# A change to a kernel

A Trainium2 kernel in raw Bass. Each change is traced through the code before it is run; then its result is given, and at the end why.

## The inputs

From the reference program:

~~~python
D_MODEL = 1024
BATCH = 1
SEQ = 512
DEPTH = 2
MEM_LEN = 256
MIX_W = D_MODEL
GROUP_W = MIX_W // 4
N_FOX_HEADS = 4
N_SB_HEADS = 4
N_MLA_HEADS = 4
N_MEM_HEADS = 4
HEAD_DIM = GROUP_W // 4
MLA_Q_RANK = 256
MLA_KV_RANK = 128
MLA_NOPE = HEAD_DIM
MLA_ROPE = 32
MLA_V = GROUP_W // N_MLA_HEADS
ROPE_THETA = 10000.0
BLOCK_Q = 128
LN_EPS = 1e-5
RMS_EPS = 1e-6
FOX_FORGET_BIAS_INIT = 3.0
DEEPNORM_ALPHA = (2 * DEPTH) ** 0.25
DEEPNORM_BETA = (8 * DEPTH) ** -0.25
SPLIT_SIZES = (GROUP_W, GROUP_W, GROUP_W, N_FOX_HEADS,
               GROUP_W, GROUP_W, GROUP_W,
               MLA_Q_RANK, MLA_KV_RANK, MLA_ROPE,
               GROUP_W,
               MIX_W)
IN_COLS = sum(SPLIT_SIZES)
GRID_W = 64
CTX_LEN = 256
HEAD_DIM_2 = 64
A_Q_HEADS = 8
A_KV_HEADS = 2
A_GROUP = A_Q_HEADS // A_KV_HEADS
A_WINDOW = 128
A_BLOCK = 128
B_HEADS = 4
NA_ROWS = 8
NA_COLS = 16
C_CHANNELS = 256
C_CONV_WIDTH = 31
A_Q_W = A_Q_HEADS * HEAD_DIM_2
A_KV_W = A_KV_HEADS * HEAD_DIM_2
def setup_inputs(seed=0):
    out = dict(first_inputs(seed))
    for name, value in second_inputs(seed + 1).items():
        if name != "x":
            out[name + "_2"] = value
    return out
def setup_inputs(seed=0):
    import zlib
    import numpy as np
    out = dict(_drawn_inputs(seed))
    spreads = {}
    factors = {'mem': 3.756,
     'ln_in_g': 2.74,
     'ln_in_b': 2.899,
     'mem_ln_g': 8.0,
     'mem_ln_b': 8.0,
     'b_forget': 64.0,
     'mla_q_norm_g': 8.0,
     'w_mla_q_up': 2.838,
     'mla_kv_norm_g': 8.0,
     'w_mem_kv': 3.435,
     'ctx_2': 200.0,
     'b_mod_2': 8.0,
     'a_sink_2': 195.213,
     'nat_bias_2': 64.0,
     'conv_b_2': 8.0,
     'conv_ln_g_2': 8.0,
     'conv_ln_b_2': 44.87,
     'c_ctx_2': 4.021}
    for name, (base, spread) in spreads.items():
        noise = np.random.default_rng([zlib.crc32(name.encode()), seed]).standard_normal(out[name].shape)
        drawn = base * np.exp(spread * noise) if base else spread * noise
        out[name] = jnp.asarray(drawn.astype(out[name].dtype))
    for name, factor in factors.items():
        out[name] = (out[name] * factor).astype(out[name].dtype)
    return out
~~~

## The kernel

This version passes the check below. Parts that the changes do not touch are left out, as marked.

~~~python
from contextlib import ExitStack
import numpy as np
import concourse.bass as bass
from concourse import mybir
F32 = mybir.dt.float32
BF16 = mybir.dt.bfloat16
I32 = mybir.dt.int32
U32 = mybir.dt.uint32
ALU = mybir.AluOpType
ACT = mybir.ActivationFunctionType
AX = mybir.AxisListType.X
P = 128
D = 1024
KD = D // P
SEQ = 512
NT = SEQ // P
CTX = 256
NC = CTX // P
DEPTH = 2
HEADS = 4
HD = 64
ROPE = 32
MLA_QK = HD + ROPE
# ... lines 24 to 31 left out
KROWS = 96
# ... lines 33 to 35 left out
CAP = 2 * SEQ // EXPERTS
CAP_C = 2 * CTX // EXPERTS
# ... lines 38 to 42 left out
O_AQ, O_AK, O_AV, O_BQ, O_BK, O_BV, O_C = 0, 512, 640, 768, 1024, 1280, 1536
# ... lines 44 to 50 left out
V_CLNG = V_CONVB + DEPTH * 2
# ... lines 52 to 82 left out
    half = ROPE // 2
# ... lines 84 to 102 left out
def build_program(nc, a, known, banks, sem_names):
    counts, marks, places, sems = {}, {}, {}, {}
    frozen = [False]
    with ExitStack() as ctx:
# ... lines 107 to 112 left out
        def done(name, event=None, by=1):
            if not frozen[0]:
                counts[name] = counts.get(name, 0) + by
                marks[(name, event)] = counts[name]
            return sem(name), by
        def at(name, event=None):
            return sem(name), known.get((name, event), 1)
# ... lines 120 to 132 left out
        qz = sb("qz", [P, HEADS, SEQ])
        kz = sb("kz", [P, HEADS, SEQ])
        probs_v = sb("probs_v", [P, 4 * 640 + NT * 256])
        probs = probs_v[:, 0:4 * 640]
# ... lines 137 to 181 left out
        QC = work[:, 5184:6208].rearrange("p (a n) -> p a n", a=HEADS)
        KC = work[:, 6208:7744].rearrange("p (a n) -> p a n", a=6)
# ... lines 184 to 206 left out
        ps = ctx.enter_context(nc.psum_tensor("ps", [P, 8, 512], F32))
# ... lines 208 to 217 left out
        def bank_of(job):
            return banks.get(("job", job), 6)
# ... lines 220 to 238 left out
        def load_slot(eng, key, src):
# ... lines 240 to 244 left out
            elif n >= RING:
                eng.wait_ge(*at(*banks.get(("last", slot_keys[n - RING]), ("job_done", None))))
# ... lines 247 to 250 left out
        def slot(pe, key):
            s, n = banks.get(("slot", key), (0, 16))
# ... lines 253 to 263 left out
        def units_of(ph):
            kind, l, part = ph
            n = NC if kind in ("ca", "cb") else NT
            return [(ph, t, hh) for t in range(n) for hh in range(HEADS)]
        def keys_of(u):
            (kind, l, part), t, hh = u
            if kind in ("fox", "mla"):
                return t + 1
            if kind in ("mem", "ca", "cb"):
                return NC
            if kind == "wa":
                return (2 if t in (0, NT - 1) else 3) + NC
            return NT + NC
        seq = {}
        def all_phases():
# ... lines 279 to 281 left out
            for l in range(DEPTH):
                for part in range(2):
                    out += [("wa", l, part)] + ([("ca", l, part)] if l == 0 else [])
                out += [("nb", l, 0)] + ([("cb", l, 0)] if l == 0 else [])
# ... lines 286 to 292 left out
        def has_sink(u):
            return u[0][0] in ("wa", "ca")
        def sink_col(u):
            (kind, l, part), t, hh = u
            c = V_SINK + 8 * l + 4 * part + hh
            return vec[:, c:c + 1]
        def chunks_of(u):
            n = keys_of(u)
# ... lines 301 to 305 left out
        def ring_col(first):
            return lambda u: col[:, first + seq[u] % UC:first + 1 + seq[u] % UC]
        nmax, rsum, rinv, esink, rmax = (ring_col(60 + UC * k) for k in range(5))
        def wide(ph):
            return ph[0] in ("wa", "nb")
        def joined(ph):
            kind, l, part = ph
            after = {"wa": "ca", "nb": "cb"}.get(kind) if l == 0 else None
            return units_of(ph) + (units_of((after, l, part)) if after else [])
        def lag_of(ph):
# ... lines 316 to 321 stand in the diff
            o = (seq[u] % n) * w
            return o, o + keys_of(u) * P
        def before(u, span):
            a0, a1 = span(u)
            for n in range(seq[u] - 1, max(seq[u] - 9, -1), -1):
                b0, b1 = span(by_seq[n])
                if a0 < b1 and b0 < a1:
                    return by_seq[n]
            return None
        def s_psum(u):
            return psflat[:, slice(*score_span(u))]
        def p_sbuf(u):
            return probs[:, slice(*probs_span(u))]
        def pair_job(u):
            return ("pv", u[0], u[1], u[2] // 2)
        def mix_out(u):
            (kind, l, part), t, hh = u
            chunk = {"fox": 0, "mla": 4, "mem": 6, "wa": 2 * part, "ca": 2 * part, "nb": 4, "cb": 4}[kind] + hh // 2
            dst = mixcT if kind in ("ca", "cb") else mixT
            return dst[:, chunk, t * P:(t + 1) * P]
        def pe_t_job(pe, job, slot_key, rhs, n, last=True):
# ... lines 343 to 349 left out
        def pe_n_job(pe, job, slot_key, lhs, tiles, last=True):
            w = slot(pe, slot_key)
            b = open_job(pe, job)
            for t in range(tiles):
                for k in range(KD):
                    mm = nc.tensor.matmul(ps[:, b, t * P:(t + 1) * P], lhs[:, k, t * P:(t + 1) * P], w[:, k, :],
                                          start=(k == 0), stop=(k == KD - 1))
            mm.then_inc(*done("job_done", job))
            if last:
                last_use(slot_key, job)
        def pe_scores(pe, u):
            (kind, l, part), t, hh = u
            w = before(u, score_span)
# ... lines 363 to 387 stand in the diff
            mm.then_inc(*done("scores", u))
        def v_block(u, j):
            (kind, l, part), t, hh = u
            if kind in ("fox", "mla", "mem"):
                return v[:, j, hh * HD:(hh + 1) * HD]
            if kind == "ca":
                return VC[:, j, part * HD:(part + 1) * HD]
            if kind == "cb":
                return VC[:, j, P + hh * HD:P + (hh + 1) * HD]
            if kind == "nb":
                return v[:, j, hh * HD:(hh + 1) * HD] if j < NT else VC[:, j - NT, P + hh * HD:P + (hh + 1) * HD]
            j0, j1 = max(t - 1, 0), min(t + 1, NT - 1)
            w = j1 - j0 + 1
            return v[:, j0 + j, part * HD:(part + 1) * HD] if j < w else VC[:, j - w, part * HD:(part + 1) * HD]
# ... lines 402 to 411 left out
        def pe_pv(pe, u):
# ... lines 413 to 417 left out
            n = keys_of(u)
            for j in range(n):
                for e, w in enumerate(pair):
                    mm = nc.tensor.matmul(ps[e * HD:(e + 1) * HD, b, 0:P], v_block(w, j),
# ... lines 422 to 439 left out
        def pe_stick(pe, l):
            for n in range(4 * HEADS + 2):
                if n < 4 * HEADS:
# ... lines 443 to 446 left out
                    nc.tensor.matmul(ps[:, n % 4, 0:w], kz[0:KROWS, hh, i * P:(i + 1) * P], qz[0:KROWS, hh, i * P:SEQ],
                                     start=True, stop=True).then_inc(*done("sb_logits", (l, n)))
                if n >= 2:
# ... lines 450 to 459 left out
                    if i == 0 and hh % 2:
# ... lines 461 to 463 left out
                        for j in range(4):
                            for e in range(2):
                                mm = nc.tensor.matmul(ps[e * HD:(e + 1) * HD, b, j * P:SEQ],
                                                      v[:, j, (hh - 1 + e) * HD:(hh + e) * HD],
# ... lines 468 to 585 left out
        def second_block_slots(l):
            def s(name, o, n):
                return [(w1(2 + l, name, c), w_cols(a["w_in_2"], l, o + c * P)) for c in range(n)]
            aq = s("aq", O_AQ, 4)
# ... lines 590 to 592 left out
        def pe_first_block(pe, l):
# ... lines 594 to 625 left out
            pe.wait_ge(*at("zero_rows", ("sb", l)))
# ... lines 627 to 677 left out
            for c in range(2):
                pe_t_job(pe, ("memk", l, c), w1(l, "mk", c), hcT, CTX)
            for c in range(2):
                pe_n_job(pe, ("memv", l, c), w1(l, "mv", c), hcT, NC)
            pe.wait_ge(*emptied(("memk", l, 1)))
            pe.wait_ge(*emptied(("memv", l, 1)))
            pe.wait_ge(*at("zero_rows", ("mem", l)))
# ... lines 685 to 688 left out
            st = ("first", l)
# ... lines 690 to 704 left out
        def pe_conv_stat(pe, l, r, name):
            n = (SEQ, CTX)[r]
# ... lines 707 to 713 left out
        def pe_second_block(pe, l):
            ht = (hT, hcT)
            def q_job(c):
                pe_t_job(pe, ("aq", l, c, 0), w1(2 + l, "aq", c), hT, SEQ, last=l > 0)
                pe_rope2(pe, l, "aq", c)
                if l == 0:
                    pe_t_job(pe, ("aq", l, c, 1), w1(2 + l, "aq", c), hcT, CTX)
            def conv_in(r):
                for name in ("a", "g"):
                    for c in range(2):
                        pe_t_job(pe, (name, l, c, r), w1(2 + l, name, c), ht[r], (SEQ, CTX)[r],
# ... lines 725 to 731 left out
            for t in range(NT, NT + NC):
                pe_head(pe, ("pre", l), t)
            wide_jobs()
            pe.wait_ge(*emptied(("turn", ("pre", l), NT + NC - 1, 1)))
            if l == 0:
                conv_in(1)
            for r in (0, 1):
                pe_n_job(pe, ("av", l, 0, r), w1(2 + l, "av", 0), ht[r], (NT, NC)[r], last=r == 1)
            for c in range(2):
                pe_t_job(pe, ("bk", l, c, 1), w1(2 + l, "bk", c), hcT, CTX, last=False)
            for c in range(2):
                pe_n_job(pe, ("bv", l, c, 1), w1(2 + l, "bv", c), hcT, NC, last=False)
# ... lines 744 to 749 left out
            pe_t_job(pe, ("ak", l, 0, 1), w1(2 + l, "ak", 0), hcT, CTX)
            for r in streams(l, "aq"):
                for c in range(2):
                    pe_t_job(pe, ("aq", l, c, r), w1(2 + l, "aq", c), ht[r], (SEQ, CTX)[r],
                             last=r == streams(l, "aq")[-1])
            if l > 0:
                pe_conv_stat(pe, l, 0, "cmean")
            pe_rope2(pe, l, "aq", 0)
            if l > 0:
                pe_conv_stat(pe, l, 0, "cvar")
            pe_rope2(pe, l, "aq", 1)
            for part in range(2):
                if part == 1:
                    wide_jobs()
                    if l == 0:
                        pe_conv_stat(pe, l, 1, "cmean")
                    q_job(2)
# ... lines 767 to 774 stand in the diff
                narrow_jobs(pe)
                pe_softmax(pe, ("wa", l, part))
            wide_jobs()
            for c in range(2):
                pe_t_job(pe, ("bk", l, c, 0), w1(2 + l, "bk", c), hT, SEQ)
            for c in range(2):
                pe_n_job(pe, ("bv", l, c, 0), w1(2 + l, "bv", c), hT, NT)
            for c in range(2):
                for r in streams(l, "bq"):
                    pe_t_job(pe, ("bq", l, c, r), w1(2 + l, "bq", c), ht[r], (SEQ, CTX)[r], last=r == streams(l, "bq")[-1])
# ... lines 785 to 790 left out
            lastu = ("cb", l, 0) if l == 0 else ("nb", l, 0)
            pe.wait_ge(*emptied(("pv", lastu, (NC if l == 0 else NT) - 1, 1)))
            st = ("mixer", l)
            tiles = list(range(NT + NC)) if l == 0 else list(range(NT))
# ... lines 795 to 819 left out
        pairs = ([ring[:, 2 * c:2 * c + 2, :].rearrange("p a b -> p (a b)") for c in range(RING // 2)]
                 + [mixT[:, 4 * c:4 * c + 4, :].rearrange("p a b -> p (a b)") for c in range(2)]
                 + [mixcT[:, :, :].rearrange("p a b -> p (a b)"), probs_v[:, 4 * 640 - D:4 * 640 + D]]
                 + [t[:, :, :].rearrange("p a b -> p (a b)") for t in (qz, kz)]
# ... lines 824 to 838 left out
        def slot_landed(l, m, e, odd, k):
            s = slot_of(l, m, odd, k)
            first = banks.get(("moe_slot", l, s), 0) + 16
            if taken_twice(l, m, k):
                return sem(f"slot{s}"), 8 * e + (first - 8 * odd)
            return sem(f"slot{s}"), 16 * e + first
# ... lines 845 to 851 left out
        def rounds(eng, body, first=1, last=EXPERTS - 1):
            for e in range(first):
                body(e)
            with eng.Fori(first, last) as i:
# ... lines 856 to 858 left out
        def pairs_of_rounds(eng, body, first=2, last=EXPERTS - 2):
            for e in range(first):
                body(e, e % 2)
            with eng.Fori(first, last, 2) as i:
# ... lines 863 to 994 left out
        def experts_act(act, l):
            rows = CAP + (CAP_C if l == 0 else 0)
            G, U, GC, UC, Y, YC = expert_banks(l)
            def modulate(e):
                act.wait_ge(*nth("xs_turned0", l, e))
                for c in range(4):
                    for r in range(2 if l == 0 else 1):
                        o, n = ((0, CAP), (CAP, CAP_C))[r]
                        ins = nc.scalar.activation(xsT[:, c, o:o + n], xs_bank(0, c, rows)[:, o:o + n],
                                                   ACT.Identity, bias=modp[:, l, 0, c, r:r + 1],
                                                   scale=modp[:, l, 1, c, r:r + 1])
# ... lines 1006 to 1040 left out
        def experts_dve(dve, l):
# ... lines 1042 to 1095 left out
            def body(e):
# ... lines 1097 to 1107 left out
                dst = hidT.rearrange("p (a j) t -> p j a t", a=2)[:, :, :, 0:CAP]
                src = ps[:, U, :].rearrange("p (j a t) -> p j a t", j=4, a=2)
                ins = nc.vector.tensor_copy(dst, src)
                if l == 0:
                    dve.wait_ge(*nth("hid_c_turned", l, e))
                    dst = hidT.rearrange("p (a j) t -> p j a t", a=4)[:, :, :, CAP:CAP + CAP_C]
# ... lines 1114 to 1129 left out
        def experts_pool(pool, l, load_rows):
            rows = CAP + (CAP_C if l == 0 else 0)
            src = a["x_norm"][l]
            dst = a["y_moe"][l]
# ... lines 1134 to 1173 left out
        def at_last_store(l):
            return sem("x_norm_stored"), known.get(("x_norm_stored_all", l), 16)
# ... lines 1176 to 1191 left out
        def dve_norm_scale(dve, event, src, dst, rows=None, final=None):
# ... lines 1193 to 1202 left out
        def dve_norm(dve, event, src, dst, rows=None, final=None):
# ... lines 1204 to 1209 left out
        def act_root(act, event, eps):
# ... lines 1211 to 1216 left out
            nc.scalar.activation(col[:, 44 + k:45 + k], col[:, 46 + k:47 + k], ACT.Exp,
                                 scale=-0.5).then_inc(*done("rstd", event))
# ... lines 1219 to 1236 left out
            if t == (0 if kind == "first" else mixer_tiles(l)[0]):
# ... lines 1238 to 1246 left out
                dve.wait_ge(*at("dve_step", ("res", job[1], mixer_tiles(l)[mixer_tiles(l).index(t) - 1], 1)))
# ... lines 1248 to 1263 left out
        def dve_head_free(dve, st, t):
            seen = xt_users[0]
            if len(seen) >= 2:
                pst, pt = seen[-2]
                dve.wait_ge(*at("job_done", ("turn", pst, pt, 1)))
                if pst[0] == "route":
                    dve.wait_ge(sem("x_norm_stored"), known.get(("x_norm_stored", pst, pt), 16))
            seen.append((st, t))
        xt_users = [[]]
        def act_head(act, st, t, root=True):
# ... lines 1274 to 1276 left out
            for half in range(2):
# ... lines 1278 to 1282 left out
                if kind == "plain":
                    dst = hcT if ctile(t) else hT
                    ins = nc.scalar.activation(dst[:, 4 * half:4 * half + 4, ts], src, ACT.Copy)
                else:
# ... lines 1287 to 1291 left out
                    for c in range(4):
                        cc = 4 * half + c
                        if kind == "pre":
                            dst = (hcT if ctile(t) else hT)[:, cc, ts]
                        else:
                            dst = h2t[:, t % 2, cc, :]
                        ins = nc.scalar.activation(dst, src[:, c, :], ACT.Identity, bias=modc[:, l, o + cc, r:r + 1],
                                                   scale=modc[:, l, o + 8 + cc, r:r + 1])
# ... lines 1300 to 1306 left out
        def act_affinities(act, st, t):
            job = ("affT", st, t)
            act.wait_ge(*at("job_done", job))
            nc.scalar.activation(affT[:, t * P:(t + 1) * P], ps[0:EXPERTS, bank_of(job), 0:P],
                                 ACT.Copy).then_inc(*done("evac_act", job))
# ... lines 1312 to 1322 left out
        def dve_topk(dve, l, r):
            o, n, s0, cap = ((0, SEQ, 0, CAP), (SEQ, CTX, CAP, CAP_C))[r]
            dve.wait_ge(*at("evac_act", ("affT", ("route", l), (NT, NT + NC)[r] - 1)))
# ... lines 1326 to 1362 left out
        def dve_moe_out(dve, l):
# ... lines 1364 to 1366 left out
            def begin(t):
                if t == 0:
                    dve.wait_ge(sem("rows_landed"), rows_landed(st))
                dve.wait_ge(*combined(l, EXPERTS - 1, NT + NC - 1 if ctile(t) else t))
# ... lines 1371 to 1383 left out
            def end(t):
# ... lines 1385 to 1402 left out
        def act_moe_out(act, l):
            st, nx = ("experts", l), ("pre", l + 1)
            tiles = list(range(NT + NC)) if l == 0 else list(range(NT))
# ... lines 1406 to 1414 left out
        def dve_softmax(dve, ph, scale_mix, between=None):
# ... lines 1416 to 1431 left out
                    nc.vector.tensor_reduce(rmax(u), s_psum(u), AX, ALU.max).then_inc(*done("dve_step", ("mx", u)))
# ... lines 1433 to 1440 left out
                    nc.vector.tensor_tensor(rmax(u), rsum(u), esink(u), ALU.add).then_inc(*done("dve_step", ("su", u)))
# ... lines 1442 to 1447 left out
            def leave(u):
                job = pair_job(u)
                dve.wait_ge(*at("job_done", job))
                src = ps[:, bank_of(job), 0:P]
                dst = mix_out(u)
                if scale_mix:
                    ins = nc.vector.tensor_tensor(dst, dst, src, ALU.mult)
                else:
                    ins = nc.vector.tensor_copy(dst, src)
# ... lines 1457 to 1469 left out
        def act_softmax(act, ph):
            us = joined(ph)
            def expo(u):
                n = seq[u]
                act.wait_ge(*at("nmax", u))
                w = before(u, probs_span)
# ... lines 1476 to 1481 left out
            def copy(u):
                n = seq[u]
                for c, blocks in enumerate(chunks_of(u)):
# ... lines 1485 to 1489 left out
                    nc.scalar.activation(probsT[:, n % 2, blocks[0]:blocks[-1] + 1, :],
                                         ps[:, 4 + m % 2, 0:len(blocks) * P].rearrange("p (b q) -> p b q", q=P),
                                         ACT.Copy).then_inc(*done("probsT_ready", (u, c)))
# ... lines 1493 to 1495 left out
                    copy(us[i - lag])
                if i < len(us):
                    expo(us[i])
                if mods_at(ph, i, 1):
                    act_mod(act, mods_at(ph, i, 1))
        def act_heads(act, name, l, c, r, dst, scale=1.0, heads=True):
# ... lines 1502 to 1510 stand in the diff
            nc.scalar.activation(dst, ps[:, bank_of(job), 0:tiles * P].rearrange("p (t n) -> p t n", t=tiles),
                                 ACT.Copy).then_inc(*done("evac_act", job))
        def act_mod(act, lj):
            job = ("mod",) + lj
            act.wait_ge(*at("job_done", job))
            nc.scalar.activation(modrow[:, :], ps[:, bank_of(job), 0:P], ACT.Copy).then_inc(*done("evac_act", job))
        def dve_mod(dve, lj):
# ... lines 1518 to 1520 left out
            src = ps[:, bank_of(job), 0:P].rearrange("p (q x) -> p q x", q=4)
            for r in range(2):
                o = V_BMOD + 48 * l + 4 * j
                dst = modc[:, l, 4 * j:4 * j + 4, r]
                ins = nc.vector.tensor_tensor(dst, src[:, :, r], vec[:, o:o + 4], ALU.add)
# ... lines 1526 to 1530 left out
        def act_gate_rows(act, l, which):
            for r in range(2 if l == 0 else 1):
                for half in range(2):
                    job = ("grow", l, which, r, half)
                    act.wait_ge(*at("job_done", job))
                    nc.scalar.activation(grow[:, r, half * 512:(half + 1) * 512], ps[:, bank_of(job), :],
                                         ACT.Copy).then_inc(*done("evac_act", job))
        def act_first_block(act, l):
            for c in range(8):
                job = ("gate", l, c)
                act.wait_ge(*at("job_done", job))
                nc.scalar.activation(mixT[:, c, :], ps[:, bank_of(job), :], ACT.Silu).then_inc(*done("evac_act", job))
# ... lines 1543 to 1547 left out
            b = bank_of(job)
# ... lines 1549 to 1551 left out
            nc.scalar.activation(kr[HD:P, :], ps[HD:P, b, :], ACT.Copy).then_inc(*done("evac_act", job))
# ... lines 1553 to 1555 left out
            nc.scalar.activation(fls[0:HEADS, 0, :], fls[0:HEADS, 0, :], ACT.Exp, scale=-1.0).then_inc(*done("act_step", ("f1", l)))
            act.wait_ge(*at("act_step", ("f1", l)))
            nc.scalar.activation(fls[0:HEADS, 0, :], fls[0:HEADS, 0, :], ACT.Ln, bias=one_col[0:HEADS]).then_inc(*done("f_log", l))
            for c in range(2):
                act_heads(act, "fq", l, c, None, qz, HD ** -0.5)
            for c in range(2):
                act_heads(act, "fk", l, c, None, kz)
# ... lines 1563 to 1565 left out
            for c in range(2):
                act_heads(act, "sq", l, c, None, qz, HD ** -0.5)
            for c in range(2):
                act_heads(act, "sk", l, c, None, kz)
# ... lines 1570 to 1574 left out
            nc.scalar.activation(ckvT, ps[:, bank_of(job), :], ACT.Copy).then_inc(*done("evac_act", job))
            for c in range(2):
                job = ("cq", l, c)
                act.wait_ge(*at("job_done", job))
                nc.scalar.activation(cqT[:, c, :], ps[:, bank_of(job), :], ACT.Copy).then_inc(*done("evac_act", job))
            for i, (job, r) in enumerate(((("kvsum", l), KVR), (("qsum", l), QR))):
                act.wait_ge(*at("job_done", job))
                nc.scalar.activation(rms[:, i, :], ps[:, bank_of(job), :], ACT.Ln, scale=1.0 / r,
                                     bias=col[:, 51:52]).then_inc(*done("evac_act", job))
                act.wait_ge(*at("evac_act", job))
                nc.scalar.activation(rms[:, i, :], rms[:, i, :], ACT.Exp, scale=-0.5).then_inc(*done("rms_inverse", job))
            for hh in range(HEADS):
                job = ("mk", l, hh)
                act.wait_ge(*at("job_done", job))
                nc.scalar.activation(kz[0:HD, hh, :], ps[0:HD, bank_of(job), :], ACT.Copy).then_inc(*done("evac_act", job))
            for half in range(2):
                job = ("mv", l, half)
                act.wait_ge(*at("job_done", job))
                nc.scalar.activation(v[:, 2 * half:2 * half + 2, :], ps[:, bank_of(job), :].rearrange("p (t n) -> p t n", t=2),
                                     ACT.Copy).then_inc(*done("evac_act", job))
            for hh in range(HEADS):
                job = ("mqu", l, hh)
                act.wait_ge(*at("job_done", job))
                nc.scalar.activation(qz[:, hh, :], ps[:, bank_of(job), :], ACT.Copy,
                                     scale=MLA_QK ** -0.5).then_inc(*done("evac_act", job))
# ... lines 1600 to 1602 left out
            for c in range(2):
                act_heads(act, "mq", l, c, None, qz, HD ** -0.5)
            for c in range(2):
                act_heads(act, "memk", l, c, None, kz)
            for c in range(2):
                act_values(act, ("memv", l, c), v[:, 0:NC, c * P:(c + 1) * P], NC)
# ... lines 1609 to 1617 left out
        def act_stick(act, l):
            def softplus(n):
# ... lines 1620 to 1627 left out
                nc.scalar.activation(t, t, ACT.Exp, scale=-1.0).then_inc(*done("act_step", ("s1", l, n)))
# ... lines 1629 to 1678 left out
        def dve_first_block(dve, l):
# ... lines 1680 to 1698 left out
                nc.vector.tensor_tensor(rope_t[R, :], cst(C_SIN, SEQ, B), x[B], ALU.mult).then_inc(*done("dve_step", ("rs", l, name)))
                nc.vector.tensor_tensor(x[R], x[R], cst(C_COS, SEQ, R), ALU.mult).then_inc(*done("dve_step", ("rc", l, name)))
# ... lines 1701 to 1718 left out
            for hh in range(HEADS):
                rotate(hh, ("mqu", l, hh), qz[:, hh, :])
# ... lines 1721 to 1724 left out
            st = ("first", l)
# ... lines 1726 to 1734 left out
        def act_conv_in(act, l):
            if l > 0:
                act.wait_ge(*at("dve_step", ("b", (("experts", l - 1), NT + NC - 1))))
            for c in range(2):
                job = ("a", l, c, 0)
                act.wait_ge(*at("job_done", job))
                nc.scalar.activation(hp[:, c, HALO:HALO + SEQ], ps[:, bank_of(job), :], ACT.Copy).then_inc(*done("evac_act", job))
            for c in range(2):
                job = ("g", l, c, 0)
                act.wait_ge(*at("job_done", job))
                nc.scalar.activation((glu, csd)[c], ps[:, bank_of(job), :], ACT.Sigmoid).then_inc(*done("evac_act", job))
        def dve_gated_unit(dve, l, r):
            n, src = ((SEQ, hp), (CTX, hpc))[r]
# ... lines 1748 to 1753 left out
        def dve_taps(dve, l, r, taps):
            n, src = ((SEQ, hp), (CTX, hpc))[r]
# ... lines 1756 to 1771 left out
        def dve_conv_centre(dve, l, r):
            n = (SEQ, CTX)[r]
            job = ("cmean", l, r)
            dve.wait_ge(*at("job_done", job))
            for c in range(2):
                ins = nc.vector.scalar_tensor_tensor(acc[:, c, 0:n], ps[:, bank_of(job), 0:n], -1.0 / 256, acc[:, c, 0:n],
# ... lines 1778 to 1781 left out
        def dve_conv_scale(dve, l, r):
            n = (SEQ, CTX)[r]
# ... lines 1784 to 1787 left out
        def act_conv_root(act, l, r):
            n = (SEQ, CTX)[r]
            job = ("cvar", l, r)
            act.wait_ge(*at("job_done", job))
            nc.scalar.activation(csd[:, 0:n], ps[:, bank_of(job), 0:n], ACT.Ln, scale=1.0 / 256,
                                 bias=col[:, 51:52]).then_inc(*done("evac_act", job))
            act.wait_ge(*at("evac_act", job))
            nc.scalar.activation(csd[:, 0:n], csd[:, 0:n], ACT.Exp, scale=-0.5).then_inc(*done("conv_inverse", (l, r)))
        def act_conv_out(act, l, r):
            n = (SEQ, CTX)[r]
            act.wait_ge(*at("conv_normed", (l, r)))
            dst = (mixT, mixcT)[r]
            for c in range(2):
                ins = nc.scalar.activation(dst[:, 6 + c, 0:n], acc[:, c, 0:n], ACT.Silu,
                                           scale=vec[:, V_CLNG + 2 * l + c:V_CLNG + 2 * l + c + 1],
                                           bias=vec[:, V_CLNB + 2 * l + c:V_CLNB + 2 * l + c + 1])
            ins.then_inc(*done("conv_out", (l, r)))
        def act_rope_in(act, l, name, c):
            job = (name, l, c, 0)
            act.wait_ge(*at("job_done", job))
            prev = {("aq", 0): ("ak", 0)}.get((name, c), (name, c - 1))
            if name == "aq":
# ... lines 1810 to 1815 stand in the diff
            nc.vector.tensor_tensor(rot_t[:, :], axial[:, SEQ:2 * SEQ], ps[:, bank_of(job), :],
                                    ALU.mult).then_inc(*done("evac_dve", job))
            nc.vector.tensor_tensor(rt1, rt1, axial[:, 0:SEQ], ALU.mult).then_inc(*done("dve_step", ("ro", l, name, c)))
            dve.wait_ge(*at("evac_dve", job))
            dve.wait_ge(*at("dve_step", ("ro", l, name, c)))
            dst = qz if name == "aq" else kz
            for e in range(2):
                R = slice(e * HD, (e + 1) * HD)
                ins = nc.vector.tensor_tensor(dst[0:HD, 2 * (c % 2) + e, :], rt1[R, :], rot_t[R, :], ALU.add)
            ins.then_inc(*done("roped", (l, name, c)))
            dve.wait_ge(*at("roped", (l, name, c)))
        axial = const[:, C_COS:C_COS + 2 * SEQ]
        def act_second_block(act, l):
            def q_job(c):
                act_rope_in(act, l, "aq", c)
                if l == 0:
                    act_heads(act, "aq", l, c, 1, QC, HD ** -0.5)
            act_conv_in(act, l)
            for t in range(NT, NT + NC):
# ... lines 1835 to 1838 left out
            act_values(act, ("av", l, 0, 1), VC[:, :, 0:P], NC)
            for c in range(2):
                act_ctx_keys(act, l, ("bk", l, c, 1), 2 + 2 * c)
            for c in range(2):
                act_values(act, ("bv", l, c, 1), VC[:, :, P + c * P:P + (c + 1) * P], NC)
# ... lines 1844 to 1848 left out
            if l == 0:
                act_conv_out(act, l, 0)
                act_rope_in(act, l, "aq", 0)
                for c in range(2):
                    act_heads(act, "aq", l, c, 1, QC, HD ** -0.5)
            else:
                act_rope_in(act, l, "aq", 0)
                act_conv_root(act, l, 0)
# ... lines 1857 to 1862 stand in the diff
                    if l == 0:
                        act_conv_root(act, l, 1)
                    q_job(3)
                    if l == 0:
# ... lines 1867 to 1872 stand in the diff
            for c in range(2):
                act_values(act, ("bv", l, c, 0), v[:, :, c * P:(c + 1) * P], NT)
            for c in range(2):
                for r in streams(l, "bq"):
                    act_heads(act, "bq", l, c, r, (qz, QC)[r], HD ** -0.5)
            act_softmax(act, ("nb", l, 0))
            act_gate_rows(act, l, 0)
            st = ("mixer", l)
            tiles = list(range(NT + NC)) if l == 0 else list(range(NT))
# ... lines 1882 to 1894 left out
        def act_conv_in_ctx(act, l):
            for c in range(2):
                job = ("a", l, c, 1)
                act.wait_ge(*at("job_done", job))
                nc.scalar.activation(hpc[:, c, HALO:HALO + CTX], ps[:, bank_of(job), 0:CTX], ACT.Copy).then_inc(*done("evac_act", job))
            for c in range(2):
                job = ("g", l, c, 1)
                act.wait_ge(*at("job_done", job))
                nc.scalar.activation(gluc[:, c, :], ps[:, bank_of(job), 0:CTX], ACT.Sigmoid).then_inc(*done("evac_act", job))
        mixcf = mixcT[:, :, :].rearrange("p a b -> p (a b)")
        hpc = mixcf[:, 0:2 * (CTX + 2 * HALO)].rearrange("p (c n) -> p c n", c=2)
        gluc = mixcf[:, 576:1088].rearrange("p (c n) -> p c n", c=2)
# ... lines 1907 to 1913 stand in the diff
                dve.wait_ge(sem("axial_landed"), 16)
            dve_gated_unit(dve, l, 0)
            dve_taps(dve, l, 0, range(TAPS))
            early = 16
            def context_taps(i):
                dve_taps(dve, l, 1, range(early + i, min(early + i + 1, TAPS)))
            if l == 0:
# ... lines 1921 to 1926 left out
                dve_rope(dve, l, "aq", 0)
                dve_rope(dve, l, "aq", 1)
            else:
                dve_rope(dve, l, "ak", 0)
                dve_conv_centre(dve, l, 0)
                dve_rope(dve, l, "aq", 0)
                dve_conv_scale(dve, l, 0)
                dve_rope(dve, l, "aq", 1)
            for part in range(2):
                if part == 1:
                    if l == 0:
                        dve_conv_centre(dve, l, 1)
                    dve_rope(dve, l, "aq", 2)
                    if l == 0:
                        dve_conv_scale(dve, l, 1)
                    dve_rope(dve, l, "aq", 3)
                dve_softmax(dve, ("wa", l, part), False, context_taps if l == 0 and part == 0 else None)
            dve_softmax(dve, ("nb", l, 0), False)
            st = ("mixer", l)
            tiles = list(range(NT + NC)) if l == 0 else list(range(NT))
# ... lines 1947 to 1951 left out
            staggered(mixer_tiles(l), [(residual, 0), (lambda t: dve_route(dve, ("route", l), t), 2),
                                       (lambda t: t == NT + NC - 1 and dve_topk(dve, l, 1), 4)])
# ... lines 1954 to 1999 left out
        def _(dve):
# ... lines 2001 to 2012 left out
            for t in (NT, NT + 1):
                dve.wait_ge(sem("ctx_landed"), 16 * NC)
# ... lines 2015 to 2018 left out
        def _(pool):
# ... lines 2020 to 2027 left out
            HR = slice(HD, KROWS)
            for l in range(DEPTH):
# ... lines 2030 to 2032 left out
                if l == 0:
                    pool.wait_ge(*at("job_done", ("turn", ("plain", -1), NT + NC - 1, 1)))
# ... lines 2035 to 2037 left out
                for k in range(2):
                    kk = slice(4 * k, 4 * k + 4)
                    pool.dma_start(wmisc[:, kk, 0:HEADS], cols[:, kk, :]).then_inc(sem("misc_landed"), 16)
                    pool.dma_start(wmisc[:, kk, HD:KROWS], w_cols(a["w_in"], l, O_KR, ROPE)[:, kk, :]).then_inc(sem("misc_landed"), 16)
                    for to, o in ((KROWS, ROPE // 2), (KROWS + ROPE // 2, 0)):
                        pool.dma_start(wmisc[:, kk, to:to + ROPE // 2],
                                       w_cols(a["w_in"], l, O_KR + o, ROPE // 2)[:, kk, :]).then_inc(sem("misc_landed"), 16)
                for k in range(2):
                    heads = a["w_mla_q_up"][l, k * P:(k + 1) * P, :].rearrange("p (h c) -> p h c", h=HEADS)
                    for to, o, n in ((0, 0, MLA_QK), (KROWS, HD + ROPE // 2, ROPE // 2), (KROWS + ROPE // 2, HD, ROPE // 2)):
# ... lines 2048 to 2051 left out
                nc.gpsimd.memset(qz[HR, :, :], 0.0).then_inc(*done("rows_zeroed", (l, 0)))
                nc.gpsimd.memset(kz[HR, :, :], 0.0).then_inc(*done("rows_zeroed", (l, 1)))
                pool.wait_ge(*at("rows_zeroed", (l, 1)))
                nc.gpsimd.memset(qz[HD:HD + 1, :, :], 1.0).then_inc(*done("fox_rows", l))
                pool.wait_ge(*at("fcum", l))
                for hh in range(HEADS):
                    pool.dma_start(kz[HD:HD + 1, hh, :], fls[hh:hh + 1, 1, :]).then_inc(sem("fcum_landed"), 16)
                pool.wait_ge(*at("scores", (("fox", l, 0), NT - 1, HEADS - 1)))
                pool.wait_ge(sem("fcum_landed"), 64 * (l + 1))
                nc.gpsimd.memset(qz[HR, :, :], 0.0)
                nc.gpsimd.memset(kz[HR, :, :], 0.0).then_inc(*done("zero_rows", ("sb", l)))
# ... lines 2063 to 2069 left out
                for hh in range(HEADS):
                    ins = nc.gpsimd.tensor_copy(kz[HR, hh, :], kr[HR, :])
                ins.then_inc(*done("kr_spread", l))
                pool.wait_ge(*at("scores", (("mla", l, 0), NT - 1, HEADS - 1)))
                nc.gpsimd.memset(qz[HR, :, :], 0.0)
                nc.gpsimd.memset(kz[HR, :, :], 0.0).then_inc(*done("zero_rows", ("mem", l)))
                load_rows(("first", l), a["ln_g"][l], a["ln_b"][l])
            for l in range(DEPTH):
                if l == 0:
# ... lines 2079 to 2081 left out
                    for t in range(NC):
# ... lines 2083 to 2086 left out
                for w in range(2):
                    chunks = slice(24 + 8 * w, 32 + 8 * w)
# ... lines 2089 to 2091 left out
                pool.wait_ge(*at("job_done", ("turn", ("pre", l), NT + NC - 1, 1)))
                nc.gpsimd.memset(hp[:, :, 0:HALO], 0.0)
                nc.gpsimd.memset(hp[:, :, HALO + SEQ:SEQ + 2 * HALO], 0.0).then_inc(*done("halo", (l, 0)))
                if l == 0:
                    nc.gpsimd.memset(hpc[:, :, 0:HALO], 0.0)
                    nc.gpsimd.memset(hpc[:, :, HALO + CTX:CTX + 2 * HALO], 0.0).then_inc(*done("halo", (l, 1)))
                pool.wait_ge(sem("mod_rows_stored"), 32 * (l + 1))
                for w in range(2):
                    pool.dma_start(modp[:, l, w, :, :].rearrange("p (a j) r -> p a (j r)", j=2),
# ... lines 2101 to 2110 stand in the diff
                    b = bias_of(hh)
# ... lines 2112 to 2118 stand in the diff
                pool.wait_ge(*at("scores", (("nb", l, 0), NT - 1, HEADS - 1)))
                load_rows(("mixer", l), a["ln1_g_2"][l], a["ln1_b_2"][l])
                tiles = list(range(NT + NC)) if l == 0 else list(range(NT))
                for t in mixer_tiles(l):
                    st = ("route", l)
                    pool.wait_ge(*at("tile_ready", (st, t)))
# ... lines 2125 to 2135 left out
        def _(sp_):
# ... lines 2137 to 2157 left out
            def moe_reload():
                sp_.wait_ge(*nth("scattered", 0, EXPERTS - 2, 16))
                for t in range(NT + NC):
                    sp_.dma_start(res(t), a["y_moe"][0][t * P:(t + 1) * P, :]).then_inc(sem(f"y_landed{t}"), 16)
            for l in range(DEPTH):
# ... lines 2163 to 2170 left out
                lastu = ("cb", l, 0) if l == 0 else ("nb", l, 0)
                heads_done = at("job_done", ("pv", lastu, (NC if l == 0 else NT) - 1, 1))
# ... lines 2173 to 2175 left out
                def slot_free(s):
                    if s < RING:
                        for key in old_keys[s:s + 2]:
                            sp_.wait_ge(*at(*banks.get(("last", key), ("job_done", None))))
                    elif s == RING:
                        sp_.wait_ge(*at("job_done", ("out", ("mixer", l), mixer_tiles(l)[-1], 1)))
                    elif s == 2 * KD:
                        sp_.wait_ge(*heads_done)
                        if l == 0:
                            sp_.wait_ge(*at("job_done", ("out", ("mixer", l), NT + NC - 1, 1)))
# ... lines 2186 to 2191 left out
                    elif s == HC:
                        if l == 0:
                            sp_.wait_ge(*residual_out("residual_stored_c"))
                        else:
                            sp_.wait_ge(*at("tile_ready", (("pre", l), NT + NC - 1)))
# ... lines 2197 to 2202 left out
                def load(m, e, odd, ks, first=False):
# ... lines 2204 to 2206 left out
                    for k in ks:
                        s = slot_of(l, m, odd, k)
                        if first:
# ... lines 2210 to 2212 left out
                        rows = slice(k * P, (k + 2) * P)
# ... lines 2214 to 2273 left out
    both = np.stack([f["c_2"][0], f["c_ctx_2"]])
# ... lines 2275 to 2299 left out
~~~

## The check

Each version is built for the chip and then run in the instruction-level simulator with its race detector on. The run must end, and the outputs must be finite and agree with the reference within bounds. A version can fail by a data race, a semaphore race, a deadlock, NaN or inf, wrong values, a read of memory that it has not written, or a refusal by the build. The simulator fills memory that was never written with NaN and refuses most reads of bytes that still belong to an earlier tile.

## Change 1, to the kernel above

~~~diff
--- before.py
+++ after.py
@@ -316,6 +316,8 @@
             return 2 if ph[0] == "nb" else 3
         def score_span(u):
             o = (seq[u] % 2) * 1024 if wide(u[0]) else (seq[u] % 4) * 512
+            if wide(u[0]):
+                o += SEQ - (keys_of(u) - NC) * P
             return o, o + keys_of(u) * P
         def probs_span(u):
             n, w = {"nb": (3, 768), "wa": (4, 640)}.get(u[0][0], (4, 512))
@@ -363,25 +365,27 @@
             if w is not None:
                 pe.wait_ge(*at("probs", w))
             S = s_psum(u)
-            q = (QC if kind in ("ca", "cb") else qz)[0:KROWS, hh, t * P:(t + 1) * P]
+            q = qz[0:KROWS, hh, t * P:(t + 1) * P]
+            own, other = slice(0, HD), slice(HD, P)
             parts = []
             if kind in ("fox", "mla"):
                 parts = [(q, kz[0:KROWS, hh, 0:(t + 1) * P], 0), (unit16, causal16, t * P)]
             elif kind == "mem":
                 parts = [(q, kz[0:KROWS, hh, 0:CTX], 0)]
             elif kind in ("ca", "cb"):
-                parts = [(q, KC[0:KROWS, part if kind == "ca" else 2 + hh, :], 0)]
+                parts = [(QC[other, hh, t * P:(t + 1) * P], KC[other, part if kind == "ca" else 2 + hh, :], 0)]
             elif kind == "nb":
-                parts = [(q, kz[0:KROWS, hh, :], 0), (q, KC[0:KROWS, 2 + hh, :], SEQ)]
+                parts = [(qz[own, hh, t * P:(t + 1) * P], kz[own, hh, :], 0),
+                         (qz[other, hh, t * P:(t + 1) * P], KC[other, 2 + hh, :], SEQ)]
             else:
                 j0, j1 = max(t - 1, 0), min(t + 1, NT - 1)
                 w = (j1 - j0 + 1) * P
-                parts = [(q, kz[0:KROWS, part, j0 * P:(j1 + 1) * P], 0)]
+                parts = [(qz[own, hh, t * P:(t + 1) * P], kz[own, part, j0 * P:(j1 + 1) * P], 0),
+                         (qz[other, hh, t * P:(t + 1) * P], KC[other, part, :], w)]
                 if t > 0:
                     parts.append((unit16, before16, 0))
                 if t < NT - 1:
                     parts.append((unit16, causal16, w - P))
-                parts += [(q, KC[0:KROWS, part, c * P:(c + 1) * P], w + c * P) for c in range(NC)]
             for lhs, rhs, o in parts:
                 mm = nc.tensor.matmul(S[:, o:o + rhs.shape[-1]], lhs, rhs, start=lhs is not unit16, stop=True,
                                       skip_group_check=True)
@@ -767,8 +771,7 @@
                     if l == 0:
                         pe_conv_stat(pe, l, 1, "cvar")
                     q_job(3)
-                pe.wait_ge(*at("roped", (l, "aq", 2 * part + 1)))
-                pe.wait_ge(*at("zero_rows", ("second", l)))
+                pe.wait_ge(*at("queries_twice", (l, 2 * part + 1)))
                 if l == 0:
                     pe.wait_ge(*emptied(("aq", l, 2 * part + 1, 1)))
                 pe.wait_ge(*emptied(("bv", l, 1, 1)))
@@ -1502,9 +1505,10 @@
             job = (name, l, c, r) if r is not None else (name, l, c)
             n = CTX if r == 1 or name == "memk" else SEQ
             act.wait_ge(*at("job_done", job))
-            for e in range(2):
-                ins = nc.scalar.activation(dst[0:HD, 2 * (c % 2) + e, 0:n], ps[e * HD:(e + 1) * HD, bank_of(job), 0:n],
-                                           ACT.Copy, scale=scale)
+            for half in {"bq0": (0, 1), "aq1": (1,), "bq1": (1,)}.get(f"{name}{r}", (0,)):
+                for e in range(2):
+                    ins = nc.scalar.activation(dst[half * HD:(half + 1) * HD, 2 * (c % 2) + e, 0:n],
+                                               ps[e * HD:(e + 1) * HD, bank_of(job), 0:n], ACT.Copy, scale=scale)
             ins.then_inc(*done("evac_act", job))
         def act_values(act, job, dst, tiles):
             act.wait_ge(*at("job_done", job))
@@ -1810,6 +1814,10 @@
                 act.wait_ge(*at("roped", (l,) + prev))
             nc.scalar.activation(rt1, ps[:, bank_of(job), :], ACT.Copy,
                                  scale=HD ** -0.5 if name == "aq" else 1.0).then_inc(*done("evac_act", job))
+        def act_queries_twice(act, l, c):
+            act.wait_ge(*at("roped", (l, "aq", c)))
+            o = 2 * (c % 2)
+            nc.scalar.activation(qz[HD:P, o:o + 2, :], qz[0:HD, o:o + 2, :], ACT.Copy).then_inc(*done("queries_twice", (l, c)))
         def dve_rope(dve, l, name, c):
             job = ("rot", l, name, c)
             dve.wait_ge(*at("job_done", job))
@@ -1857,6 +1865,7 @@
             act_rope_in(act, l, "aq", 1)
             if l > 0:
                 act_conv_out(act, l, 0)
+            act_queries_twice(act, l, 0)
             for part in range(2):
                 if part == 1:
                     q_job(2)
@@ -1867,6 +1876,9 @@
                         act_conv_out(act, l, 1)
                 if part == 0 or l == 0:
                     roots_table()
+                if part == 1:
+                    act_queries_twice(act, l, 2)
+                act_queries_twice(act, l, 2 * part + 1)
                 act_softmax(act, ("wa", l, part))
             for c in range(2):
                 act_heads(act, "bk", l, c, 0, kz)
@@ -1907,7 +1919,7 @@
         def act_ctx_keys(act, l, job, first):
             act.wait_ge(*at("job_done", job))
             for e in range(2):
-                ins = nc.scalar.activation(KC[0:HD, first + e, :], ps[e * HD:(e + 1) * HD, bank_of(job), 0:CTX], ACT.Copy)
+                ins = nc.scalar.activation(KC[HD:P, first + e, :], ps[e * HD:(e + 1) * HD, bank_of(job), 0:CTX], ACT.Copy)
             ins.then_inc(*done("evac_act", job))
         def dve_second_block(dve, l):
             if l == 0:
@@ -2101,10 +2113,6 @@
                                    a["mod_rows"][l][w].rearrange("(a p j) r -> p a (j r)", p=P,
                                                                  j=2)).then_inc(sem("modp_landed"), 16)
                 pool.wait_ge(*at("halo", (l, streams(l, "a")[-1])))
-                nc.gpsimd.memset(QC[HR, :, :], 0.0)
-                nc.gpsimd.memset(KC[HR, :, :], 0.0)
-                nc.gpsimd.memset(qz[HR, :, :], 0.0)
-                nc.gpsimd.memset(kz[HR, :, :], 0.0).then_inc(*done("zero_rows", ("second", l)))
                 for hh in range(HEADS):
                     if hh == 0:
                         pool.wait_ge(*at("conv_out", (l, streams(l, "a")[-1])))
@@ -2112,7 +2120,6 @@
                     pool.dma_start(b[0:64, 0:960], a["nat_bias_2"][l, hh]).then_inc(sem("bias_landed"), 16)
                     pool.dma_start(b[64:P, 64:1024], a["nat_bias_2"][l, hh]).then_inc(sem("bias_landed"), 16)
                     pool.wait_ge(sem("bias_landed"), 32 * (HEADS * l + hh + 1))
-                    pool.wait_ge(*at("zero_rows", ("second", l)))
                     rows14 = b[:, 64:960].rearrange("p (s k) -> p s k", k=64)
                     nc.gpsimd.tensor_tensor(rows14, rows14, cst(C_COLMASK, 64).unsqueeze(1).broadcast_to([P, 14, 64]),
                                             ALU.add).then_inc(*done("bias_ready", (l, hh)))
~~~

### Trace

1. Hunks in order.
 - `score_span` moves wide units up inside their 1024-column half of `ps`.
 - `pe_scores` splits operands into partitions 0:64 (`own`) and 64:128 (`other`). It issues the `KC` part of `wa` as one 256-column matmul.
 - The PE wait before each `wa` phase changes from `roped`/`zero_rows` to `queries_twice`.
 - `act_heads` writes half 0, half 1 or both of `qz`/`QC`.
 - A new ACT copy duplicates `qz` into the upper half under the new semaphore `queries_twice`, called for c = 0, 1, 2, 3.
 - `act_ctx_keys` writes `KC[HD:P]`.
 - Pool loses four memsets, the `("second", l)` increment and one wait.

2. New column numbers for `wa`, where `keys_of` is 4 at t = 0 and 3, and 5 at t = 1 and 2.
 - t = 0: `o += 512 - 256`, so slot 0 spans 256..768. Own keys take 256..512 and context 512..768.
 - t = 1: `o += 128`, so slot 0 spans 128..768. Own keys take 128..512 and context 512..768.
 - t = 3: as t = 0; in slot 1 that is 1280..1792.
 - `nb`: 6 keys, `o += 0`, own 0..512 and context 512..768.

 No matmul crosses a 2 KiB bank, and context always starts at a bank edge.

3. Does the context matmul with `start=True` now destroy the own part before `before16` and `causal16` add to it? The Trainium skill's PSUM page says `first_mm` clears bits over the one bank holding the output. Own keys and both masks lie in the even bank, context in the odd one, so the bits stay set for the `unit16` adds.

4. Can the two row tiles collide? In `wa` and `nb`, rows 0:64 write the even bank and rows 64:128 the odd bank, so within those phases the pair never shares a bank. The masks use `unit16` in the own bank; its shape is in left-out lines, but the old order also put it directly on own scores there. No fault is shown.

5. Who writes each newly read half?
 - `qz[HD:P]` for `wa`: the ACT copy, after `roped` for each c.
 - `qz[HD:P]` for `nb`: key `"bq0"` gives halves (0, 1).
 - `QC[HD:P]`: keys `"aq1"` and `"bq1"` give (1,).
 - `KC[HD:P]` rows 2..5 for `bk`: `act_ctx_keys`. The `ak` call is in left-out lines, but the `KC` chunk for `ak` is expected through that same function; that cannot be seen.

 `kz` and `qz` above 64 are otherwise no longer read in the second block with 96 rows. The removed zeros therefore have no printed reader left.

6. Is `queries_twice` counted correctly? For l = 0 the ACT order is c = 0, 1 before part 0, then 2, 3 before part 1, giving 1, 2, 3, 4. PE waits on c = 1 (2) and c = 3 (4). l = 1 continues at 5. One engine increments, so the wait has one meaning.

 Could it deadlock? ACT waits `roped` for 0 and 1, which DVE issues before `dve_softmax` of part 0; for part 1, `dve_rope` 2 and 3 precede that softmax. No cycle appears.

7. Does the copy for c = 2 overwrite queries still read by part 0? ACT reaches it after `act_rope_in` for c = 2, which waits `job_done` of `("aq", l, 2, 0)`. PE issues that job after the part 0 softmax, and the skill states that matmuls complete in program order. The overwrite is ordered. The ACT copy from partitions 0:64 to 64:128 is SBUF to SBUF with equal shapes, and passing lines already shift partitions the other way on ACT.

8. Pool's removed wait `at("zero_rows", ("second", l))` before `rows14`: the preceding wait on `bias_landed` covers the DMA data, and the wait's producer is removed too. No orphan wait remains in the printed code.

9. Is the reuse guard still valid with moved spans? `before` returns the newest of the last eight units whose columns overlap, and `pe_scores` waits `probs` for it. Within `wa`, t = 2 slot 0 is 128..768 and t = 3 slot 0 is 256..768, so they overlap and the guard holds.

10. The switch from `wa` to `ca` at l = 0, part 0. `joined` puts `ca` straight after the 16 `wa` units. Visible phases have 16 or 8 units. The first-block phases `fox`, `mla`, `mem` are 16 each; their listing is left out, but any such sum leaves the `wa` start at 0 mod 4. Call it S.
 - S+14: t = 3, slot 0, 256..768, banks 0 and 1.
 - S+15: slot 1, 1280..1792, banks 2 and 3.
 - S+16: first `ca`, `(seq % 4) * 512 = 0`, 2 keys, span 0..256, bank 0.

 For S+16, `before` tests S+15 (no), S+14 (256..768 against 0..256: no), S+13 and S+12 (no), S+11 (no), S+10 (t = 2, slot 0, 128..768: yes). PE waits `probs` of S+10, not of S+14. Under the old formula S+14 spanned 0..512 and was found.

11. Does another PE wait cover S+14? `lag_of` returns 3 for `wa`, and the body of `pe_softmax` is left out. With a lag of 3, the transposes done by the time of S+16 reach at most S+13, so they imply `probs` up to S+13. No printed line orders S+16 after the exponent of S+14.

12. What is then concurrent? DVE's `tensor_reduce(rmax(u), s_psum(u), ...)` and ACT's exponent of S+14 read columns 256..512 of bank 0 while PE writes columns 0..256 of bank 0 in all four quadrants. The columns are disjoint, but the skill's PSUM page says a different address in the same bank and quadrant still collides and corrupts the read.

13. The next units repeat it in part. S+17 (512..768) overlaps S+14 and waits. S+18 (1024..1280) misses S+15 (1280..1792) and settles on S+11, so bank 2 is exposed too. `nb` to `cb` is safe because `nb` begins at column 0 of its half. From `ca` to the next `wa`, S+24 at 256..768 meets S+21 at 512..768 and waits.

14. Weighing: values, rows, counts and operand placement hold in the printed lines. The break is a PSUM bank shared by PE with a reader, after the shifted spans hid S+14 and S+15 from `before`. Nothing printed orders these, so a detector that works by bank should report it at the first `wa` to `ca` switch. The doubt is whether it compares banks or only bytes, and what the left-out softmax body waits on. The forecast is a data race.

Verdict before the run: it fails with a data race (chance of passing: 33 in 100).

### Result

The version failed with a data race.

~~~text
PsumBankConflict: PSUM bank conflict (core 0): PE WRITE(ps) and the earlier DVE READ(ps) both use PSUM bank 0, partitions 0-31, and nothing orders them: the earlier instruction is DVE instruction #863 and engine PE is only synchronized with DVE instructions through #860.
Prior Instruction I-13825 : DVE TensorReduce wait:S[probs]>=107 out=[dt.float32@col_set+78:[[80, 128], [1, 1]]] in=[dt.float32@ps_set+256:[[4096, 128], [1, 512]]] op=AluOpType.max axis=AxisListType.X  update:S[dve_step]++1
Current Instruction I-4029 :  PE Matmult wait:S[probs]>=107 out=[dt.float32@ps_set:[[4096, 128], [1, 256]]] in=[dt.float32@work_set+550976:[[8512, 64], [1, 256]], dt.float32@work_set+549952:[[8512, 64], [1, 128]]] start_tensor_calc=True stop_tensor_calc=True tile_size=(64, 128) tile_position=(64, 0)  update:S[scores]++1
~~~

## Trying a fix

Steps 10 to 12 found it: the DVE read at ps+256 is S+14's, the PE write at ps+0 is S+16's, and `probs` 107 covers only S+10. The guard must compare whole banks, in `pe_scores`; that also catches S+15 before S+18.

~~~diff
--- before.py
+++ after.py
@@ -320,4 +320,7 @@
                 o += SEQ - (keys_of(u) - NC) * P
             return o, o + keys_of(u) * P
+        def score_banks(u):
+            o, end = score_span(u)
+            return o // 512 * 512, (end + 511) // 512 * 512
         def probs_span(u):
             n, w = {"nb": (3, 768), "wa": (4, 640)}.get(u[0][0], (4, 512))
@@ -362,5 +365,5 @@
         def pe_scores(pe, u):
             (kind, l, part), t, hh = u
-            w = before(u, score_span)
+            w = before(u, score_banks)
             if w is not None:
                 pe.wait_ge(*at("probs", w))
~~~

With spans rounded to 512 columns, S+16 waits for `probs` of S+14 and S+18 for S+15, while the shifted columns stay. Waiting on newer units could deadlock, but the distance of two units is the one that `wa` already uses inside a phase, and the passing kernel had it at this switch. What remains is a second fault behind the first, in values, left-out lines or the new half-partition operands. Chance of passing: 83 in 100.

The patched version passed the check.

The pass confirms the whole-bank guard: S+16 now waits for `probs` of S+14, and no second fault showed. It cures the fault, though it was not run on a chip. It gives up only the overlap of those scores with the older unit's reads; the moved spans and the split operands stay. The S+18 guard had no run of its own. "`probs` 107 covers only S+10" is too narrow: that count takes in earlier units too.

## Why change 1 failed

The rule is that two engines must not access one PSUM bank at the same time in the same 32-partition quadrant, whatever their columns; the Trainium skill's PSUM page states it per bank and quadrant. Before the change, the span 0..512 of a four-key lower-half `wa` unit overlapped the first `ca` unit's 0..256, so `before` chose the right unit. On a chip, accesses that overlap in time would raise a collision error and corrupt reads.

The trace in hindsight. Steps 10 to 12 decided the case, and they hold. Step 13's columns for S+18 recount: 1024..1280 misses 1280..1792 while both use bank 2. Its conclusion that bank 2 is exposed is not shown: by the count of step 11, the transposes done by the time of S+18 can reach S+15 and so may already wait for its `probs`, which depends on the left-out body of `pe_softmax`. With the patch the guard itself chooses S+15, since `score_banks` gives 1024..1536 against 1024..2048; the message names only the pair in bank 0. Step 1 calls 1024 columns a half of `ps`, but `ps` has 4096; they are half of the four banks that hold scores.

Step 14's doubts are settled: the checker compares banks, and no left-out wait covers the reduce. Step 11 rested partly on the left-out body of `pe_softmax`, step 5 on the unseen `ak` call, and step 4 on the unseen shape of `unit16`.

To carry over. When a change moves PSUM spans off bank boundaries, recheck every reuse guard that compares columns: two spans can be disjoint in columns and still share a bank, especially where one phase hands over to another with a different layout.
